# A change to a kernel

A Trainium2 kernel in raw Bass. Each change is traced through the code before it is run; then its result is given, and at the end why.

## The inputs

From the reference program:

~~~python
D_MODEL = 1024
BATCH = 1
SEQ = 512
DEPTH = 1
N_HEADS = 16
HEAD_DIM = 64
N_KV = 4
GROUP = N_HEADS // N_KV
ROPE_DIM = HEAD_DIM // 4
ROPE_THETA = 500000.0
CMP_BLOCK = 32
CMP_STRIDE = 16
CMP_HIDDEN = 4 * HEAD_DIM
SEL_BLOCK = 64
SEL_TOPK = 16
WINDOW = 512
Q_BLOCK = 128
CONV_DIM = D_MODEL
CONV_WIDTH = 31
D_FF = ((8 * D_MODEL // 3 + 255) // 256) * 256
EPS = 1e-6
SPLIT_SIZES = [N_HEADS * HEAD_DIM] + [N_KV * HEAD_DIM] * 6 + [3 * N_HEADS, CONV_DIM, CONV_DIM, D_MODEL, D_MODEL]
IN_COLS = sum(SPLIT_SIZES)
_first_inputs = first_inputs
_narrow_inputs = first_inputs
POOL_WINDOWS = (2, 4, 8, 16)
N_POOL_GROUPS = 4
POOL_WIDTH = D_MODEL // 2
POOL_GROUP = POOL_WIDTH // N_POOL_GROUPS
POOL_OUT_GROUP = D_MODEL // N_POOL_GROUPS
DN_HEADS = 8
DN_HEAD_DIM = 128
DN_WIDTH = DN_HEADS * DN_HEAD_DIM
CONV_K = 4
CHUNK = 64
D_FF_2 = 4 * D_MODEL
PLE_DIM = 256
LN_EPS = 1e-5
RMS_EPS = 1e-6
L2_EPS = 1e-6
DEEPNORM_ALPHA = (2.0 * DEPTH) ** 0.25
QKV_WIDTH = 3 * DN_WIDTH
def setup_inputs(seed=0):
    out = dict(first_inputs(seed))
    for name, value in second_inputs(seed + 1).items():
        if name != "x":
            out[name + "_2"] = value
    for name, value in third_inputs(seed + 2).items():
        if name != "x":
            out[name + "_3"] = value
    return out
def setup_inputs(seed=0):
    import zlib
    import numpy as np
    out = dict(_drawn_inputs(seed))
    spreads = {}
    factors = {'g_mix_3': 2.69, 'g_pe_3': 19.821, 'sinks_3': 4.763, 'rel_bias_3': 4.497}
    for name, (base, spread) in spreads.items():
        noise = np.random.default_rng([zlib.crc32(name.encode()), seed]).standard_normal(out[name].shape)
        drawn = base * np.exp(spread * noise) if base else spread * noise
        out[name] = __import__('jax').numpy.asarray(drawn.astype(out[name].dtype))
    for name, factor in factors.items():
        out[name] = (out[name] * factor).astype(out[name].dtype)
    return out
~~~

## The kernel

This version passes the check below. Parts that the changes do not touch are left out, as marked.

~~~python
import math
from contextlib import ExitStack
import numpy as np
import concourse.bass as bass
from concourse import mybir
F32 = mybir.dt.float32
F32R = mybir.dt.float32r
I32 = mybir.dt.int32
ALU = mybir.AluOpType
ACT = mybir.ActivationFunctionType
AX = mybir.AxisListType
P = 128
S = 512
D = 1024
KT = D // P
TT = S // P
# ... lines 17 to 30 stand in the diff
       + [(f"{n}_{q}_2", 8) for q in range(4) for n in ("up", "down")] + [("ple_2", 8)],
    3: [("qk_3", 12), ("kb_3", 1), ("v_3", 5), ("gate_a_3", 8), ("gate_b_3", 8), ("up_3", 8), ("w_o_3", 8)]
       + [(f"{n}_{q}_3", 8) for q in range(4) for n in ("up", "down")] + [("ple_3", 10)],
}
def plan(blocks):
    first, count, n = {}, {}, 0
# ... lines 37 to 85 left out
    first = (m % 2 == 1) & (k == m - 1)
# ... lines 87 to 99 left out
def build(nc, t, out, blocks=(1, 2, 3)):
    ctx = ExitStack()
    FIRST, COUNT, LAST, n_units = plan(blocks)
    with ctx:
# ... lines 104 to 107 left out
        psum = ctx.enter_context(nc.psum_tensor("bank", [P, 8 * 512], F32))
        bank = [psum[:, 512 * i:512 * i + 512] for i in range(8)]
        raw = sb("raw", [P, 2, 1024])
        w_hi = sb("w_hi", [P, 2, KT, P], F32R)
        w_lo = sb("w_lo", [P, 2, KT, P], F32R)
        X = sb("X", [P, KT, S])
        with nc.sbuf_tensor("act_f", [P, 4 * KT * S], F32) as act_f:
# ... lines 115 to 118 left out
        MASKS = 3 * P + TT * NC2 + 2 * NKV * NC2
        with nc.sbuf_tensor("big_r", [P, BIG], F32R) as big_r:
            pass
        big = sb("big", [P, BIG])
        cols = sb("cols", [P, N_COLS])
        cst = sb("cst", [P, N_CONSTS])
        tmp = sb("tmp", [P, 4, S])
        stat = sb("stat", [P, 2, S])
        edge = sb("edge", [P, 24])
        HI, LO = (act[:, 0, 0], act[:, 1, 0]), (act[:, 0, 1], act[:, 1, 1])
        EMB = big_r[:, 2 * P:2 * P + 4 * S].rearrange("p (x c t) -> p x c t", x=2, t=S)
        HI, LO = HI + (EMB[:, 0],), LO + (EMB[:, 1],)
        A, B, E = 0, 1, 2
        def col(block, name, i=0, n=1):
            return cols[:, bass.ds(COLS[block][0][name] + i, n)]
        def const(block, name, n=1, i=0):
            at = CONSTS[block][0][name] + i
            return cst[:, at:at + n]
        def edge_col(name, k):
            return edge[:, bass.ds(COLS[2][0][name] + k, 1)]
        ident, ones = const(1, "ident", 128), const(1, "ones", 128)
        IDENT_R, CAUSAL_R, CAUSAL_2R = big_r[:, 0:P], big_r[:, P:2 * P], big_r[:, P:3 * P]
        CMP_MASK_R = big_r[:, 3 * P:3 * P + TT * NC2]
        KC_R = big_r[:, 3 * P + TT * NC2:MASKS].rearrange("p (x g n) -> p x g n", x=2, g=NKV)
# ... lines 143 to 145 left out
        def score_tile(n):
            kw = (n % 4 + 1) * P
# ... lines 148 to 159 left out
        Z = region(KT * ZW).rearrange("p (c t) -> p c t", t=ZW)
        Z_OUT = Z[:, :, TAPS - 1:]
        QUERIES = big_r[:, at[0]:at[0] + 16 * S].rearrange("p (h t) -> p h t", t=S)
        QK = region(16 * S).rearrange("p (c t) -> p c t", t=S)
# ... lines 164 to 172 left out
        SCR = region(4 * S)
        COS, SIN = SCR[:, 0:S], SCR[:, S:2 * S]
# ... lines 175 to 179 left out
        VC_T = region(NKV * DH)
        O_TOK = region(2 * S).rearrange("p (b q n) -> p b q n", b=2, q=TT)
        CW2K = region(2 * P).rearrange("p (c d) -> p c d", c=2)
        CW2V = region(2 * DH).rearrange("p (c d) -> p c d", c=2)
        CST = region(4)
        CMP_FACTOR = region(8).rearrange("p (b q) -> p b q", b=2)
        MX = region(4).rearrange("p (b k) -> p b k", b=2)
# ... lines 187 to 192 stand in the diff
        QKV_T = QKV[:, :, PAD:]
        OUT2 = QKV_T[:, 16:24]
        Z_GATE, GATE_B2 = QKV_T[:, 0:8], QKV_T[:, 8:16]
# ... lines 196 to 198 left out
        U_POOL = region(4 * (S + 16)).rearrange("p (c t) -> p c t", t=S + 16)
# ... lines 200 to 240 left out
        w_loaded = [sem("w_loaded_even"), sem("w_loaded_odd")]
        w_hi_ready, w_lo_ready = sem("w_hi_ready"), sem("w_lo_ready")
        mm_done = sem("mm_done")
        act_read, dve_read = sem("act_read"), sem("dve_read")
# ... lines 245 to 249 left out
        pad_cleared, conv_tap, conv_done = sem("pad_cleared"), sem("conv_tap"), sem("conv_done")
        rope_table, swapped, roped = sem("rope_table"), sem("swapped"), sem("roped")
        pair_keys_in, x_back, out_stored = sem("pair_keys_in"), sem("x_back"), sem("out_stored")
        blocks_made, hidden_ready, cmp_sum, cmp_ready = (
            sem("blocks_made"), sem("hidden_ready"), sem("cmp_sum"), sem("cmp_ready"))
        qk_done, neg_ready, exp_done, tr_done, pt_act, pv_done, merged = (
            sem(n) for n in ("qk_done", "neg_ready", "exp_done", "tr_done", "pt_act", "pv_done", "merged"))
        pads_zero, combined, o_turned, gates_open, attn_gated = (
            sem(n) for n in ("pads_zero", "combined", "o_turned", "gates_open", "attn_gated"))
        raw_kept, q_hi_made, q_lo_made, k_hi_made, k_lo_made, kc_hi_made = (
# ... lines 260 to 271 left out
        rope_sin, o_read = sem("rope_sin"), sem("o_read")
        early_in, pivot_ready, pivot_made, shifted, eps_ready, eps_added = (
            sem(n) for n in ("early_in", "pivot_ready", "pivot_made", "shifted", "eps_ready", "eps_added"))
# ... lines 275 to 277 left out
        tok_tr, tok_kept = sem("tok_tr"), sem("tok_kept")
# ... lines 279 to 296 left out
            def add(self, k, n=1):
                self[k] = self[k] + n
                return self[k]
# ... lines 300 to 312 left out
        def _(pool):
            if 1 in blocks:
                pool.memset(Z[:, :, 0:TAPS - 1], 0.0).then_inc(pad_cleared, 1)
            def low_half(U, u):
                pool.wait_ge(w_hi_ready, U + 1)
                pool.tensor_tensor(w_lo[:, u], raw[:, u].rearrange("p (k n) -> p k n", k=KT),
                                   w_hi[:, u].bitcast(F32), ALU.subtract).then_inc(w_lo_ready, 1)
            def low_halves(a, b):
                with pool.Fori(a // 2, b // 2) as i:
                    for u in range(2):
                        low_half(2 * i + u, u)
            def decay_arguments(h):
# ... lines 325 to 332 left out
                pool.tensor_tensor(d, d, GC[:, :, h:h + 1].to_broadcast([P, TT, P]), ALU.subtract).then_inc(rb_step, 1)
                pool.wait_ge(rb_step, 3 * h + 1)
                pool.tensor_tensor(d, d, const(2, "mask", 128).unsqueeze(1).to_broadcast([P, TT, P]), ALU.add).then_inc(rb_step, 1)
# ... lines 336 to 339 left out
                                   ALU.add).then_inc(rb_masked, 1)
            if 2 not in blocks:
                low_halves(0, n_units)
# ... lines 343 to 349 stand in the diff
                decay_arguments(1)
                for h in range(1, 9):
                    if h < 8:
                        pool.wait_ge(qg_ready, h + 1)
                    low_half(heads + 2 * h, 0)
                    if h + 1 < 8:
                        decay_arguments(h + 1)
                    low_half(heads + 2 * h + 1, 1)
# ... lines 358 to 360 left out
                for n, zeros in enumerate((VP[:, 0::2, :, DH:P], VP[:, 1::2, :, 0:DH], VW[:, 0::2, :, DH:P], VW[:, 1::2, :, 0:DH])):
                    low_half(early + n, n % 2)
                    pool.memset(zeros, 0.0).then_inc(pads_zero, 1)
                low_halves(early + 4, late)
                pool.wait_ge(mm_done, FIRST["ple_2"] + 6)
                pool.wait_ge(w_lo_ready, late)
                for n, (rows, parity, tiles) in enumerate(((slice(DH, P), 0, slice(0, 4)), (slice(DH, P), 0, slice(5, 8, 2)),
                                                           (slice(0, DH), 1, slice(0, 4)), (slice(0, DH), 1, slice(5, 8, 2)))):
                    pool.memset(KEYS3[rows, parity, tiles], 0.0).then_inc(pads_zero, 1)
                    pool.wait_ge(pads_zero, 3 + 5 + n)
                low_halves(late, n_units)
        @block.scalar
        def _(a):
            c = Count()
            def link(ins):
                ins.then_inc(act_step, 1)
                a.wait_ge(act_step, c.add("step"))
# ... lines 378 to 383 left out
                    a.dma_start(cols[:], t["cols"][b - 1]).then_inc(params_in, 16)
            def split_hi(U, u):
# ... lines 386 to 391 stand in the diff
            def tables(name):
                a.preload_act_table_set(name)
            LOG_EXP, SIGMOID, SILU = "natural_log_exp_and_others", "sigmoid_and_others", "silu_and_others"
            def rstd(to=1, dst=None):
                a.wait_ge(var_ready, c.add("var"))
                link(a.activation(stat[:, 0], stat[:, 0], ACT.Ln))
                a.activation(stat[:, to] if dst is None else dst, stat[:, 0], ACT.Exp, scale=-0.5).then_inc(rstd_ready, 1)
            def shifted_rstd():
                a.wait_ge(mean_ready, 1 + c.add("shifted_mean"))
                a.activation(stat[:, 0], bank[6][:], ACT.Square, scale=1.0 / D).then_inc(delta_squared, 1)
# ... lines 402 to 405 left out
            def norm_out(gain, bias, dst, extra=None, between=lambda k: None):
                base = c["x_normed"]
                for k in range(KT):
                    a.wait_ge(x_scaled, base + k + 1)
                    if extra is None:
                        a.activation(HI[dst][:, k], X[:, k], ACT.Identity, bias=bias(k), scale=gain(k)).then_inc(hi_made, 1)
                    a.activation(X[:, k], X[:, k], ACT.Identity, bias=bias(k), scale=gain(k)).then_inc(x_normed, 1)
                    if extra is not None:
                        a.wait_ge(x_normed, base + k + 1)
# ... lines 415 to 430 left out
            def loop(name, epilogue=None, begun=False):
                first, n = FIRST[name], COUNT[name]
                def two(i, begun=False):
                    for u in range(2):
                        s = (first + u) % 2
                        if u or not begun:
                            split_hi(first + 2 * i + u + 1, 1 - s)
                        if epilogue:
                            epilogue(i, u, first + 2 * i + u, s)
# ... lines 440 to 443 left out
            def stage_with_operand(name, block, gain, dst, to=1):
                base, next_unit = c["dve_read"], FIRST[name] + KT + 1
# ... lines 446 to 458 left out
            def stage_with_shifted_sums(name):
                base = c["dve_read"]
                tables(LOG_EXP)
                for k in range(KT + 1):
                    if k < KT:
                        split_hi(FIRST[name] + k + 1, (FIRST[name] + k + 1) % 2)
                    if k:
                        j = k - 1
                        a.wait_ge(dve_read, base + j + 1)
                        if j:
                            a.wait_ge(eps_added, j)
                        a.activation(tmp[:, 0], X[:, j], ACT.Square, scale=math.sqrt(1e-5)).then_inc(eps_ready, 1)
                        a.wait_ge(shifted, j + 1)
                        if j >= 2:
                            a.wait_ge(sq_added, (KT - 1) * (c["sq"] // KT) + j - 1)
                        a.activation(tmp[:, 1], SHIFTED_1[:, j], ACT.Square).then_inc(sq_ready, 1)
# ... lines 475 to 486 stand in the diff
                        if k >= 2:
                            a.wait_ge(tok_tr, base + k - 1)
                        a.activation(stat[:, k % 2], bank[U % 2][:], func(k)).then_inc(act_read, 1)
                    if k >= 1:
                        a.wait_ge(tok_tr, base + k)
                        for to, which in dst(k - 1):
                            ins = a.copy(to, bank[6 + (k - 1) % 2].rearrange("p (q n) -> p q n", q=TT)[:, :, which])
                        ins.then_inc(tok_kept, 1)
                c.add("read", n if copied else 0)
                c.add("tok", n)
# ... lines 497 to 504 left out
            def scaled_gate(func):
                base = c["gate_scaled"]
                def epilogue(i, u, U, s):
                    if u == 0:
                        a.wait_ge(gate_scaled, base + i + 1)
                        a.activation(tmp[:, 2], tmp[:, 2], func).then_inc(act_read, 1)
                return epilogue
            def embedding_gates(b):
                base, scaled = c["added"], c["gate_scaled"]
# ... lines 514 to 552 left out
            def block_1():
# ... lines 554 to 557 left out
                a.wait_ge(w_loaded[0], 16)
                a.copy(w_hi[:, 0].rearrange("p k n -> p (k n)"), raw[:, 0]).then_inc(w_hi_ready, 1)
                rstd(dst=bank[7][:])
                for k in range(KT):
                    a.wait_ge(full_made, k + 1)
                    a.copy(HI[A][:, k], QK[:, k]).then_inc(hi_made, 1)
                    if k == 1:
                        split_hi(1, 1)
                gated("conv_gate", ACT.Sigmoid, True)
                split_hi(FIRST["qk"] + 1, (FIRST["qk"] + 1) % 2)
                a.wait_ge(rope_table, 1)
# ... lines 569 to 598 stand in the diff
                        a.wait_ge(q_lo_made, min(8 - 2 * c, 7))
                    for h in (2 * c, 2 * c + 1):
                        hi, _, raw_q = query_parts(h)
                        ins = a.copy(hi, raw_q)
                    ins.then_inc(q_hi_made, 1)
                def keys_high(g):
                    for j in range(2):
                        for half in range(2):
# ... lines 607 to 627 stand in the diff
                def keep_gate(p, at):
                    a.wait_ge(mm_done, FA + p + 1)
                    a.copy(GA[:, p], at).then_inc(act_read, 1)
                for p in range(2):
                    split_hi(FA + p + 1, (FA + p + 1) % 2)
# ... lines 633 to 636 left out
                def silus(first, end, base):
                    tables(SILU)
                    for k in range(first, end):
                        a.wait_ge(centered, base + KT + k + 1)
                        if k >= 2:
                            a.wait_ge(lo_made, KT + k - 1)
                        a.activation(tmp[:, k % 2], Z_OUT[:, k], ACT.Silu, bias=col(1, "conv_nb", k),
                                     scale=col(1, "conv_ng", k)).then_inc(full_made, 1)
                def exps(n):
                    b, kw = n % 2, (n % 4 + 1) * P
# ... lines 647 to 654 left out
                def keep_pt(n):
# ... lines 656 to 659 left out
                    kw = (qt + 1) * P
# ... lines 661 to 682 left out
                base = c["centered"]
# ... lines 684 to 1035 left out
        def _(v):
            c = Count()
            def link(ins):
                ins.then_inc(dve_step, 1)
                v.wait_ge(dve_step, c.add("step"))
# ... lines 1041 to 1231 left out
            def scaled_operands(name, dst):
                first, n = FIRST[name], COUNT[name] // 2
                reads, used, made = c["act_read"], c["dve_read"], c["made"]
                with v.Fori(0, n) as i:
# ... lines 1236 to 1244 left out
                    hi = HI[dst][:, bass.ds(i, 1), :].rearrange("p a t -> p (a t)")
                    lo = LO[dst][:, bass.ds(i, 1), :].rearrange("p a t -> p (a t)")
# ... lines 1247 to 1253 left out
            def block_1():
# ... lines 1255 to 1276 left out
                parts = [6.28125, 0.0019340515136718750]
# ... lines 1278 to 1281 left out
                def conv_gate(i):
                    g = 2 * i + 1
                    v.wait_ge(act_read, i + 1)
                    v.wait_ge(mm_done, FIRST["conv_gate"] + g + 1)
                    v.tensor_tensor(Z_OUT[:, i], bank[1][:], tmp[:, 2], ALU.mult).then_inc(dve_read, 1)
                def conv_taps(first, end, acc_of):
                    for n in range(first, end):
                        i, j, b = n // (2 * TAPS), n % (2 * TAPS) // 2, n % 2
                        k = 2 * i + b
                        src, acc, w = Z[:, k, j:j + S], acc_of(b), col(1, "conv_w", TAPS * k + j)
                        if j:
                            v.wait_ge(conv_tap, 2 * (TAPS - 1) * i + 2 * j + b - 1)
                        else:
                            v.wait_ge(dve_read, k + 1)
                            if i:
                                v.wait_ge(conv_done, 2 * i + b - 1)
                        if j == 0:
                            v.tensor_scalar(acc, src, w, col(1, "conv_b", k), ALU.mult, ALU.add).then_inc(conv_tap, 1)
                        elif j < TAPS - 1:
                            v.scalar_tensor_tensor(acc, src, w, acc, ALU.mult, ALU.add).then_inc(conv_tap, 1)
                        else:
                            v.scalar_tensor_tensor(src, src, w, acc, ALU.mult, ALU.add).then_inc(conv_done, 1)
                in_psum = lambda b: bank[4 + b][:]
                def last_taps(k, first, end, acc):
                    for j in range(first, end):
# ... lines 1307 to 1312 stand in the diff
                            v.scalar_tensor_tensor(acc, src, w, acc, ALU.mult, ALU.add).then_inc(conv_tap, 1)
                        else:
                            v.scalar_tensor_tensor(src, src, w, acc, ALU.mult, ALU.add).then_inc(conv_done, 1)
                EARLY, PER_GATE = KT * TAPS * 3 // 4, 13
                for i in range(KT):
                    conv_gate(i)
                    if i == 1:
                        v.wait_ge(pad_cleared, 1)
# ... lines 1321 to 1355 stand in the diff
                for i in range(8):
                    v.wait_ge(q_hi_made, i + 1)
                    for h in (14 - 2 * i, 15 - 2 * i):
# ... lines 1359 to 1365 stand in the diff
                for dst, name, width in ((IDENT_R, "ident", P), (CAUSAL_R, "causal", P), (CAUSAL_2R[:, P:], "causal", P),
                                         (CMP_MASK_R.rearrange("p (q n) -> p q n", q=TT)[:, :, 0:NCMP], "cmp_mask", TT * NCMP)):
                    src = const(1, name, width)
                    v.tensor_copy(dst, src if width == P else src.rearrange("p (q n) -> p q n", q=TT)).then_inc(masks_made, 1)
                v.wait_ge(kc_hi_made, 1)
                v.tensor_tensor(KC_R[:, 1, :, 0:NCMP], bank[6][:, 0:124].rearrange("p (g n) -> p g n", g=NKV),
                                KC_R[:, 0, :, 0:NCMP].bitcast(F32), ALU.subtract).then_inc(cmp_ready, 1)
                for g in range(NKV):
                    for j in range(2):
                        for half in range(2):
                            own = key_half(g, 0, j, g % 2).bitcast(F32)
                            v.wait_ge(k_hi_made, 4 * g + 2 * j + 2)
                            v.tensor_tensor(key_half(g, 1, j, half), key_raw(g, j), own, ALU.subtract).then_inc(k_lo_made, 1)
# ... lines 1379 to 1397 left out
                def compressed_shift(h):
# ... lines 1399 to 1403 left out
                    v.tensor_tensor(PC[:, :, 0:NCMP], sc, per_row(CST), ALU.subtract).then_inc(c_shifted, 1)
                def compressed_sum(h):
                    to = CMP_FACTOR[:, h % 2]
                    v.wait_ge(c_exp, h + 1)
                    link(v.tensor_reduce(to, PC[:, :, 0:NCMP], AX.X, ALU.add))
                    link(v.reciprocal(to, to))
                    link(v.tensor_tensor(to, to, V_TOK[:, 4, :, h:h + 1].rearrange("p q a -> p (q a)"), ALU.mult))
# ... lines 1411 to 1417 stand in the diff
                compressed_sum(0)
                for n in range(N + 3):
                    if n >= 3:
                        combine(n - 3)
                    if n + 1 < N:
                        maxima(n + 1)
                    if n % 4 == 1 and n // 4 + 1 < NH:
# ... lines 1425 to 1432 stand in the diff
                v.wait_ge(o_read, 8)
                v.wait_ge(conv_done, KT)
# ... lines 1435 to 1438 left out
                for k in range(KT):
                    v.tensor_tensor(Z_OUT[:, k], Z_OUT[:, k], stat[:, 1], ALU.mult).then_inc(centered, 1)
# ... lines 1441 to 1444 left out
                with v.Fori(0, 4) as i:
                    for u in range(2):
                        n = 2 * i + u
                        z = Z[:, bass.ds(n, 1), TAPS - 1:].rearrange("p a t -> p (a t)")
                        hi = HI[A][:, bass.ds(n, 1), :].rearrange("p a t -> p (a t)")
                        lo = LO[A][:, bass.ds(n, 1), :].rearrange("p a t -> p (a t)")
                        g = GA[:, bass.ds(n, 1), :].rearrange("p a t -> p (a t)")
                        v.tensor_tensor(g, g, TURNED[:, bass.ds(n, 1), :].rearrange("p a t -> p (a t)"), ALU.mult).then_inc(attn_gated, 1)
# ... lines 1453 to 1476 left out
            def squared_relu(name, dst, scaled=False):
# ... lines 1478 to 1480 left out
                with v.Fori(0, 4) as i:
                    for u in range(2):
# ... lines 1483 to 1497 left out
                        hi = HI[dst][:, bass.ds(n, 1), :].rearrange("p a t -> p (a t)")
                        lo = LO[dst][:, bass.ds(n, 1), :].rearrange("p a t -> p (a t)")
# ... lines 1500 to 1905 left out
        def _(pe):
            c = Count()
            def three(o, l_hi, l_lo, r_hi, r_lo, start, stop):
                pe.matmul(o, l_hi, r_hi, start=start, stop=False)
                pe.matmul(o, l_hi, r_lo, start=False, stop=False)
                return pe.matmul(o, l_lo, r_hi, start=False, stop=stop)
# ... lines 1912 to 1917 left out
            def unit(U, s, dst, nk=KT, made=None, before_last=None, to=None):
                pe.wait_ge(w_lo_ready, U + 1)
                for k in range(nk):
                    if before_last and k == nk - 1:
                        before_last()
                    if made is not None:
                        pe.wait_ge(lo_made, made + k + 1)
                    ins = three(bank[s if to is None else to][:], w_hi[:, s, k], w_lo[:, s, k], HI[dst][:, k], LO[dst][:, k],
                                k == 0, k == nk - 1)
                ins.then_inc(mm_done, 1)
            def banks_free():
                pe.wait_ge(act_read, c["act_read"])
                pe.wait_ge(dve_read, c["dve_read"])
                if c["gate_scaled"]:
                    pe.wait_ge(gate_scaled, c["gate_scaled"])
# ... lines 1933 to 1972 left out
            def pivot(ready, value, src):
                def begin():
# ... lines 1975 to 1977 left out
            def single(name, reader, dst, nk=KT, fresh=False, pivot=None, paired=False):
                first, key = FIRST[name], "act_read" if reader is act_read else "dve_read"
                base = c[key]
                banks_free()
                def two(i, before_last=None):
                    for u in range(2):
                        pe.wait_ge(reader, base + 2 * i + (u - 1 if base + u else 0))
                        unit(first + 2 * i + u, (first + u) % 2, dst, nk, c["made"] if fresh and u == 0 else None,
                             before_last if u else None)
                begin = 0
                if pivot is not None:
                    two(0, pivot)
                    begin = 1
                if paired:
                    pair_fresh(name, dst)
                    begin = 1
                with pe.Fori(begin, COUNT[name] // 2) as i:
                    two(i)
                c.add(key, COUNT[name])
                if fresh:
                    c.add("made", nk)
            def pairs(name, even=0, odd=0, fresh=None):
# ... lines 2000 to 2002 left out
                def two(i):
                    pe.wait_ge(act_read, abase + i)
                    unit(first + 2 * i, first % 2, even, made=c["made"] if fresh == even else None)
                    pe.wait_ge(dve_read, dbase + i)
                    unit(first + 2 * i + 1, (first + 1) % 2, odd, made=c["made"] if fresh == odd != even else None)
# ... lines 2008 to 2015 left out
            def token_major(name, n, between=lambda k: None, reader=act_read):
                tok, key = c["tok"], "act_read" if reader is act_read else "dve_read"
                for k in range(n + 1):
                    if k < n:
                        U = FIRST[name] + k
                        pe.wait_ge(reader, c[key] + max(k - 1, 0))
                        unit(U, U % 2, A)
                        between(k)
                    if k >= 1:
                        pe.wait_ge(reader, c[key] + k)
                        if tok + k > 2:
                            pe.wait_ge(tok_kept, tok + k - 2)
                        for q in range(TT):
                            ins = pe.transpose(bank[6 + (k - 1) % 2][:, q * P:q * P + P], stat[:, (k - 1) % 2, q * P:q * P + P], ident)
                        ins.then_inc(tok_tr, 1)
                c.add(key, n)
                c.add("tok", n)
            def block_1():
                pe.wait_ge(early_in, 32)
# ... lines 2035 to 2067 stand in the diff
                        ins = pe.matmul(bank[7][0:NCMP, g * DH:(g + 1) * DH], HID[:, 1, mt, g * NCMP:(g + 1) * NCMP], CW2V[:, mt],
                                        start=mt == 0, stop=mt == 1)
                ins.then_inc(cmp_sum, 1)
                FA = FIRST["attn_gate"]
                banks_free()
                for p in range(2):
                    unit(FA + p, (FA + p) % 2, A)
# ... lines 2075 to 2127 left out
                def values(n):
# ... lines 2129 to 2139 left out
                    pe.matmul(o[:, 2], PCT[:, h % 2, qt * P:qt * P + P], VC_T[:, g * DH:(g + 1) * DH],
                              start=True, stop=True).then_inc(pv_done, 1)
                def turn_heads(hp):
                    pe.wait_ge(combined, 8 * hp + 8)
                    for q in range(TT):
                        ins = pe.transpose(bank[3][:, q * P:q * P + P], O_TOK[:, hp % 2, q], ident)
                    ins.then_inc(o_turned, 1)
                pe.wait_ge(act_read, c["act_read"] + 2)
# ... lines 2148 to 2153 stand in the diff
                for n in range(N + 2):
                    if n < 6 * KT:
                        gate_filler(n)
                    if 1 <= n <= N:
                        transposes(n - 1)
                    if n + 1 < N:
                        scores(n + 1)
                    if n % 4 == 0 and n // 4 + 1 < NH:
# ... lines 2162 to 2421 left out
            def block_3():
# ... lines 2423 to 2532 left out
                first, base = FIRST["up_3"], c["dve_read"]
# ... lines 2534 to 2557 left out
def units(w):
    K, N = w.shape
    n = -(-N // P)
    u = np.zeros((n, P, KT, P), np.float32)
    w = np.pad(w, ((0, 0), (0, n * P - N)))
    u[:, :, 0:K // P] = w.reshape(K // P, P, n, P).transpose(2, 1, 0, 3)
    return u.reshape(n, P, KT * P)
def interleave(*parts):
    return np.stack(parts, 1).reshape(-1, P, KT * P)
def embedding_units(gate, proj):
    four = proj.reshape(2, P, 2, 4, P).transpose(2, 1, 3, 0, 4).reshape(2, 1, P, KT * P)
    g = units(gate)
    return four[0], four[1], g
def vec(v):
    return np.asarray(v).reshape(-1, P).T
def stream_1(z):
# ... lines 2574 to 2582 stand in the diff
        parts.append(units(z["w_ffn_down"][a:b]))
    return parts
def stream_2(z):
    w = z["w_in_2"][0]
    edges = np.cumsum([0, D // 2, 3 * D, D, 16, D, D])
    pool, qkv, gz, ba, ga, gb = [units(w[:, a:b]) for a, b in zip(edges[:-1], edges[1:])]
    pw = z["pool_w_2"][0].reshape(4, P, 2, P).transpose(1, 0, 2, 3).reshape(1, P, KT * P)
    first, second, gates = embedding_units(z["ple_gate_w_2"][0], z["ple_proj_w_2"][0])
    parts = [pool, ba, qkv, pw, interleave(gz, gb), ga, units(z["w_out_2"][0]), first, second]
# ... lines 2592 to 2594 left out
def stream_3(z):
# ... lines 2596 to 2599 left out
    parts = [qa, ka, qb, kb, va, vb, ga, gb, up, units(z["w_o_3"][0])]
    for q in range(4):
        parts += [units(z["w_ff1_3"][0][:, q * D:(q + 1) * D]), units(z["w_ff2_3"][0][q * D:(q + 1) * D])]
    first, second, gates = embedding_units(z["w_pg_3"][0], z["w_pe_3"][0])
# ... lines 2604 to 2626 left out
def arrays_of(z, blocks=(1, 2, 3)):
    w2 = z["cmp_k_w2"].reshape(2, P, DH).transpose(1, 0, 2)
    parts = [u for b in blocks for u in {1: stream_1, 2: stream_2, 3: stream_3}[b](z)]
# ... lines 2630 to 2632 left out
    return {
        "w": np.concatenate(parts + [np.zeros((n, P, KT * P), np.float32)]),
        "cols": columns(z),
        "consts": constants(),
        "x": features_first(z["x"]),
        "p2": features_first(z["p_2"]),
        "p3": features_first(z["p_3"]),
# ... lines 2640 to 2645 stand in the diff
def bucket_of_distance():
    dist = 255 - np.arange(384)
    safe = np.maximum(dist, 1).astype(np.float32)
# ... lines 2649 to 2662 left out
~~~

## The check

Each version is built for the chip and then run in the instruction-level simulator with its race detector on. The run must end, and the outputs must be finite and agree with the reference within bounds. A version can fail by a data race, a semaphore race, a deadlock, NaN or inf, wrong values, a read of memory that it has not written, or a refusal by the build. The simulator fills memory that was never written with NaN and refuses most reads of bytes that still belong to an earlier tile.

## Change 1, to the kernel above

~~~diff
--- before.py
+++ after.py
@@ -17,14 +17,14 @@
 NH, DH, NKV = 16, 64, 4
 GROUP = NH // NKV
 TAPS = 31
-ROPED = [12, 13, 10, 11, 8, 9, 0, 1, 2, 3, 4, 5, 6, 7]
-SWAPS = ((2, 3, 4), (5, 6, 7), (8, 9), (10, 11), (12, 13))
+QK_ORDER = [12, 13, 14, 15, 8, 9, 10, 11, 0, 1, 2, 3, 4, 5, 6, 7]
+ROPED = [n for n in QK_ORDER if n < 14]
 NCMP = 31
 DFF1 = 2816
 NSLICE1 = DFF1 // P
 NEG = -1.0e30
 PLANS = {
-    1: [("conv_gate", 16), ("qk", 16), ("token_major", 5), ("compress", 8), ("attn_gate", 8), ("conv_merge_gate", 8), ("conv_out", 8),
+    1: [("conv_gate", 16), ("qk", 16), ("token_major", 5), ("compress", 4), ("attn_gate", 8), ("conv_merge_gate", 8), ("conv_out", 8),
         ("attn_out", 8),
         ("ffn_up_0", 16), ("ffn_down_0", 8), ("ffn_up_1", 16), ("ffn_down_1", 8), ("ffn_up_2", 12), ("ffn_down_2", 8)],
     2: [("pool_in", 4), ("beta_a", 1), ("qkv", 24), ("pool_w", 1), ("z_gate_b", 16), ("gate_a_2", 8), ("w_out_2", 8), ("proj_2", 2)]
@@ -187,6 +187,9 @@
         SUMS = region(8).rearrange("p (b k) -> p b k", b=4)
         FACTOR = region(2)
         HID = stat.rearrange("p a t -> p (a t)")[:, 0:4 * 124].rearrange("p (m c n) -> p m c n", m=2, c=2)
+        HID_T = stat[0:124, 1].rearrange("p (m n) -> p m n", m=2)
+        BLOCKS = act_f[:, 2 * KT * S:2 * KT * S + 4 * 8 * 124].rearrange("p (m c g n) -> p m c g n", m=2, c=16, g=NKV)
+        CW1K = act_f[:, 3 * KT * S:4 * KT * S].rearrange("p (c n) -> p c n", n=256)
         at[0] = 0
         PAD = 3
         QKV = region(24 * (S + PAD)).rearrange("p (c t) -> p c t", t=S + PAD)
@@ -343,7 +346,14 @@
             else:
                 heads, end = FIRST["pool_w"], FIRST["pool_w"] + 18
                 assert heads % 2 == 0
-                low_halves(0, heads)
+                whole, rest = FIRST["compress"], FIRST["attn_gate"]
+                low_halves(0, whole - 1)
+                low_half(whole - 1, 0)
+                for U in range(whole, rest):
+                    pool.wait_ge(mm_done, U + 1)
+                    pool.memset(w_lo[:, U % 2, 0, U - whole:U - whole + 1].bitcast(F32), 0.0).then_inc(w_lo_ready, 1)
+                low_half(rest, 1)
+                low_halves(rest + 1, heads)
                 low_half(heads, 0)
                 decay_arguments(0)
                 low_half(heads + 1, 1)
@@ -386,6 +396,10 @@
                 a.wait_ge(w_loaded[u], (U - u) * 8 + 16)
                 a.wait_ge(mm_done, U - 1)
                 a.copy(w_hi[:, u].rearrange("p k n -> p (k n)"), raw[:, u]).then_inc(w_hi_ready, 1)
+            def pass_hi(U, u):
+                a.wait_ge(mm_done, min(U - 1, FIRST["compress"]))
+                n = U - FIRST["compress"]
+                a.copy(w_hi[:, u, 0, n:n + 1], ident[:, 0:1]).then_inc(w_hi_ready, 1)
             def split_rest(done):
                 for U in range(done, n_units):
                     split_hi(U, U % 2)
@@ -475,12 +489,12 @@
                 c.add("sq", KT)
                 c.add("shifted", KT)
                 c.add("dve_read", KT)
-            def token_major(name, n, dst, func=lambda k: ACT.Copy, between=lambda k: None, copied=True):
+            def token_major(name, n, dst, func=lambda k: ACT.Copy, between=lambda k: None, copied=True, whole=False):
                 base = c["tok"]
                 for k in range(n + 1):
                     if k < n:
                         U = FIRST[name] + k
-                        split_hi(U + 1, (U + 1) % 2)
+                        (pass_hi if whole and k == n - 1 else split_hi)(U + 1, (U + 1) % 2)
                         between(k)
                     if k < n and copied:
                         a.wait_ge(mm_done, U + 1)
@@ -569,30 +583,27 @@
                 link(a.activation(COS, SIN, ACT.Abs))
                 a.activation(SIN, SIN, ACT.Sin).then_inc(rope_table, 1)
                 a.activation(COS, COS, ACT.Sin, bias=const(1, "half_pi"), scale=-1.0).then_inc(rope_table, 1)
-                def keep_qk(begin, end, scale):
-                    first = FIRST["qk"]
-                    def two(i, begun=False):
-                        for u in range(2):
-                            U, s = first + 2 * i + u, (first + u) % 2
-                            if u or not begun:
-                                split_hi(U + 1, 1 - s)
-                            a.wait_ge(mm_done, U + 1)
-                            a.activation(QK[:, bass.ds(2 * i + u, 1), :].rearrange("p a t -> p (a t)"), bank[s][:], ACT.Copy,
-                                         scale=scale).then_inc(act_read, 1)
-                    if begin == 0:
-                        two(0, True)
-                    with a.Fori(max(begin, 1), end) as i:
-                        two(i)
-                keep_qk(0, 4, DH ** -0.5)
-                keep_qk(4, 8, 1.0)
+                a.copy(bank[7][:], COS).then_inc(rope_table, 1)
+                def keys_weights(n):
+                    a.dma_start(CW1K[:, 4 * n:4 * n + 4].rearrange("p c n -> p (c n)"), t["cw1k"][:, 1024 * n:1024 * n + 1024])\
+                     .then_inc(early_in, 16)
+                def pairs_of_positions(m, g):
+                    src = QK[(g % 2) * DH:(g % 2) * DH + DH, 12 + 2 * m + g // 2, :]
+                    a.dma_start(X[0:DH, 4 * m + g, :], src).then_inc(pair_keys_in, 16)
+                    a.dma_start(X[DH:P, 4 * m + g, 0:S - 1], src[:, 1:S]).then_inc(pair_keys_in, 16)
+                for j, chunk in enumerate(QK_ORDER):
+                    U = FIRST["qk"] + j
+                    if j:
+                        split_hi(U + 1, (U + 1) % 2)
+                    a.wait_ge(mm_done, U + 1)
+                    a.activation(QK[:, chunk], bank[U % 2][:], ACT.Copy, scale=DH ** -0.5 if chunk < 8 else 1.0).then_inc(act_read, 1)
+                    if 4 <= j < 8:
+                        a.wait_ge(roped, 2)
+                        for g in (2 * (j % 2), 2 * (j % 2) + 1):
+                            pairs_of_positions((j - 4) // 2, g)
+                    if j >= 8 and j % 2 == 0:
+                        keys_weights((j - 8) // 2)
                 c.add("read", 16)
-                def pairs_of_positions():
-                    a.wait_ge(roped, 2)
-                    for m in range(2):
-                        for g in range(NKV):
-                            src = QK[(g % 2) * DH:(g % 2) * DH + DH, 12 + 2 * m + g // 2, :]
-                            a.dma_start(X[0:DH, 4 * m + g, :], src).then_inc(pair_keys_in, 16)
-                            a.dma_start(X[DH:P, 4 * m + g, 0:S - 1], src[:, 1:S]).then_inc(pair_keys_in, 16)
                 def query_high(c):
                     a.wait_ge(raw_kept, 2)
                     if c <= 3:
@@ -607,21 +618,32 @@
                             a.copy(key_half(g, 0, j, half), key_raw(g, j)).then_inc(k_hi_made, 1)
                 tables(SIGMOID)
                 token_major("token_major", 5, lambda k: [(V_TOK[:, k], slice(0, P))],
-                            lambda k: ACT.Sigmoid if k == 4 else ACT.Copy, lambda k: pairs_of_positions() if k == 0 else None)
+                            lambda k: ACT.Sigmoid if k == 4 else ACT.Copy,
+                            lambda k: [query_high(n) for n in ((), (), (7, 6), (5, 4), (3, 2))[k]], whole=True)
                 tables(SILU)
-                for k in range(8):
-                    U = FIRST["compress"] + k
-                    split_hi(U + 1, (U + 1) % 2)
-                    if k % 2:
-                        m, mt = k // 4, k // 2 % 2
-                        a.wait_ge(mm_done, U + 1)
-                        a.activation(HID[:, m, mt], bank[2 + k // 2][:, 0:124], ACT.Silu).then_inc(hidden_ready, 1)
-                    query_high(7 - k)
+                def hidden_by_position(m):
+                    a.activation(HID_T[:, m], bank[6 + m][0:124, 0:256], ACT.Silu).then_inc(hidden_ready, 1)
+                def hidden_turned(m):
+                    a.copy(HID[:, m].rearrange("p c n -> p (c n)"), bank[2 + m][:, 0:248]).then_inc(hidden_ready, 1)
+                FC = FIRST["compress"]
+                for k in range(1, 4):
+                    pass_hi(FC + k, (FC + k) % 2)
+                query_high(1)
+                query_high(0)
+                a.wait_ge(cmp_sum, 1)
+                hidden_by_position(0)
+                a.wait_ge(cmp_sum, 2)
+                hidden_turned(0)
+                a.wait_ge(pads_zero, 3)
+                a.wait_ge(cmp_sum, 3)
+                a.copy(KC_R[:, 0, :, 0:NCMP], bank[6][:, 0:124].rearrange("p (g n) -> p g n", g=NKV)).then_inc(kc_hi_made, 1)
+                a.wait_ge(mm_done, FC + 4)
+                hidden_by_position(1)
+                split_hi(FC + 4, FC % 2)
+                a.wait_ge(cmp_sum, 4)
+                hidden_turned(1)
                 tables(LOG_EXP)
-                a.wait_ge(pads_zero, 3)
-                a.wait_ge(cmp_sum, 1)
-                a.copy(KC_R[:, 0, :, 0:NCMP], bank[6][:, 0:124].rearrange("p (g n) -> p g n", g=NKV)).then_inc(kc_hi_made, 1)
-                a.wait_ge(cmp_sum, 2)
+                a.wait_ge(cmp_sum, 5)
                 a.copy(VC_T[0:NCMP, :], bank[7][0:NCMP, 0:NKV * DH]).then_inc(cmp_ready, 1)
                 FA = FIRST["attn_gate"]
                 a.wait_ge(blocks_made, 4)
@@ -1307,6 +1329,8 @@
                         src, w = Z[:, k, j:j + S], col(1, "conv_w", TAPS * k + j)
                         if j:
                             v.wait_ge(conv_tap, (TAPS - 1) * k + j)
+                        else:
+                            v.wait_ge(conv_done, k)
                         if j == 0:
                             v.tensor_scalar(acc, src, w, col(1, "conv_b", k), ALU.mult, ALU.add).then_inc(conv_tap, 1)
                         elif j < TAPS - 1:
@@ -1321,35 +1345,35 @@
                     if 1 <= i < KT - 1:
                         conv_taps(PER_GATE * (i - 1), PER_GATE * i, in_psum)
                 c.add("dve_read", 8)
-                conv_taps(PER_GATE * (KT - 2), EARLY, in_psum)
-                v.wait_ge(rope_table, 3)
-                link(v.tensor_scalar(SIN, SIN, const(1, "rope_s"), None, ALU.mult))
-                def blocks_with_positions(m):
-                    full = tmp[:, 2:4].rearrange("p a t -> p (a t)")[:, 0:8 * 124]
+                taken = PER_GATE * (KT - 2)
+                def blocks_with_positions(m, half):
                     v.wait_ge(pair_keys_in, 16 * 16)
-                    for half in range(2):
-                        for j in range(8):
-                            at_j = 2 * (8 * half + j)
-                            ins = v.tensor_scalar(full.rearrange("p (c g n) -> p c g n", c=8, g=NKV)[:, j],
-                                                  X[:, 4 * m:4 * m + 4, at_j:at_j + 16 * 30 + 1:16],
-                                                  col(1, "cmp_pos", 16 * m + 8 * half + j), None, ALU.add)
-                        link(ins)
-                        at_c = 2048 * m + 8 * half * 124
-                        hi = HI[B].rearrange("p c t -> p (c t)")[:, at_c:at_c + 8 * 124]
-                        lo = LO[B].rearrange("p c t -> p (c t)")[:, at_c:at_c + 8 * 124]
-                        link(v.tensor_copy(hi, full))
-                        v.tensor_tensor(lo, full, hi.bitcast(F32), ALU.subtract).then_inc(blocks_made, 1)
-                        v.wait_ge(blocks_made, 2 * m + half + 1)
-                for k, chunk in enumerate(ROPED):
+                    for j in range(8 * half, 8 * half + 8):
+                        ins = v.tensor_scalar(BLOCKS[:, m, j], X[:, 4 * m:4 * m + 4, 2 * j:2 * j + 16 * 30 + 1:16],
+                                              col(1, "cmp_pos", 16 * m + j), None, ALU.add)
+                    ins.then_inc(blocks_made, 1)
+                    v.wait_ge(blocks_made, 2 * m + half + 1)
+                def rope(k):
+                    chunk, swapped_k = ROPED[k], bank[2 + k % 2][:]
                     v.wait_ge(swapped, k + 1)
-                    v.tensor_tensor(tmp[:, k % 2], bank[2 + k % 2][:], SIN, ALU.mult).then_inc(rope_sin, 1)
-                    link(v.tensor_tensor(QK[:, chunk], QK[:, chunk], COS, ALU.mult))
+                    v.tensor_tensor(swapped_k, swapped_k, SIN, ALU.mult).then_inc(rope_sin, 1)
+                    link(v.tensor_tensor(QK[:, chunk], QK[:, chunk], bank[7][:] if k < 12 else COS, ALU.mult))
                     v.wait_ge(rope_sin, k + 1)
-                    v.tensor_tensor(QK[:, chunk], QK[:, chunk], tmp[:, k % 2], ALU.add).then_inc(roped, 1)
-                    if k == 7:
-                        blocks_with_positions(0)
-                    if k == 11:
-                        blocks_with_positions(1)
+                    v.tensor_tensor(QK[:, chunk], QK[:, chunk], swapped_k, ALU.add).then_inc(roped, 1)
+                for j in range(16):
+                    if j == 1:
+                        v.wait_ge(rope_table, 4)
+                        link(v.tensor_scalar(SIN, SIN, const(1, "rope_s"), None, ALU.mult))
+                    with_rope = j >= 2 and QK_ORDER[j - 2] < 14
+                    if with_rope:
+                        rope(ROPED.index(QK_ORDER[j - 2]))
+                    if 10 <= j < 14:
+                        blocks_with_positions((j - 10) // 2, j % 2)
+                    n = 7 - 3 * with_rope - 4 * (10 <= j < 14)
+                    conv_taps(taken, taken + n, in_psum)
+                    taken += n
+                rope(12)
+                rope(13)
                 v.tensor_copy(K_RAW, QK[:, 8:12]).then_inc(raw_kept, 1)
                 v.tensor_copy(Q_RAW, QK[:, 0]).then_inc(raw_kept, 1)
                 v.wait_ge(raw_kept, 2)
@@ -1359,7 +1383,9 @@
                         hi, lo, raw_q = query_parts(h)
                         ins = v.tensor_tensor(lo, raw_q, hi.bitcast(F32), ALU.subtract)
                     ins.then_inc(q_lo_made, 1)
-                    last_taps(KT - 2, 4 * i, min(4 * i + 4, TAPS), tmp[:, 0])
+                    n = -(-(EARLY - taken) // (8 - i))
+                    conv_taps(taken, taken + n, in_psum)
+                    taken += n
                 v.wait_ge(tok_kept, 5)
                 for q in range(TT):
                     link(v.tensor_scalar(V_TOK[:, 4, q, 0:NH], V_TOK[:, 4, q, 0:NH], const(1, "cmp_valid", 1, q), None, ALU.mult))
@@ -1411,7 +1437,7 @@
                 def keep_heads(hp):
                     v.wait_ge(o_turned, hp + 1)
                     v.tensor_copy(TURNED[:, hp], bank[3]).then_inc(o_read, 1)
-                N = NH * TT
+                N, taken = NH * TT, 0
                 v.wait_ge(pads_zero, 3)
                 compressed_shift(0)
                 maxima(0)
@@ -1425,8 +1451,10 @@
                         compressed_shift(n // 4 + 1)
                     if n % 4 == 3 and n // 4 + 1 < NH:
                         compressed_sum(n // 4 + 1)
-                    if n < TAPS:
-                        last_taps(KT - 1, n, n + 1, stat[:, 1])
+                    if n < 48:
+                        for j in range(taken, taken + 1 + (n % 4 == 0) + (n in (2, 6))):
+                            last_taps(KT - 2 + j // TAPS, j % TAPS, j % TAPS + 1, stat[:, 1])
+                        taken = j + 1
                     if n >= 12 and (n - 12) % 8 == 0:
                         keep_heads((n - 12) // 8)
                 keep_heads(7)
@@ -2035,33 +2063,53 @@
                 sum_squares()
                 pairs("conv_gate")
                 pe.wait_ge(params_in, c.add("params", 16 * 5))
-                single("qk", act_read, A)
-                banks_free()
                 def swap(k):
                     if k >= 2:
                         pe.wait_ge(roped, k - 1)
                     pe.matmul(bank[2 + k % 2][:], const(1, "swap", 128), QK[:, ROPED[k]], start=True, stop=True).then_inc(swapped, 1)
-                swap(0)
-                swap(1)
-                token_major("token_major", 5, lambda k: [swap(n) for n in SWAPS[k]])
+                first, base = FIRST["qk"], c["act_read"]
+                banks_free()
+                for j in range(16):
+                    pe.wait_ge(act_read, base + max(j - 1, 0))
+                    unit(first + j, (first + j) % 2, A)
+                    if j and QK_ORDER[j - 1] < 14:
+                        pe.wait_ge(act_read, base + j)
+                        swap(ROPED.index(QK_ORDER[j - 1]))
+                c.add("act_read", 16)
+                token_major("token_major", 5, lambda k: swap(13) if k == 0 else None)
+                def turn_hidden(m):
+                    for mt in range(2):
+                        ins = pe.transpose(bank[2 + m][:, mt * 124:(mt + 1) * 124], HID_T[:, m, mt * P:mt * P + P], ident[0:124, 0:124])
+                    ins.then_inc(cmp_sum, 1)
+                def one_chunk(m, n, w):
+                    if n % 8 == 0:
+                        pe.wait_ge(blocks_made, 2 * m + n // 8 + 1)
+                    return pe.matmul(bank[6 + m][0:124, 0:256], BLOCKS[:, m, n].rearrange("p g n -> p (g n)"), w,
+                                     start=n == 0, stop=n == 15)
+                def values_part(k):
+                    U = FIRST["compress"] + k
+                    pe.wait_ge(w_loaded[U % 2], (U - U % 2) * 8 + 16)
+                    for n in range(4):
+                        ins = one_chunk(1, 4 * k + n, raw[:, U % 2, 256 * n:256 * n + 256])
+                    ins.then_inc(mm_done, 1)
+                pe.wait_ge(tok_kept, 5)
+                values_part(0)
+                values_part(1)
+                pe.wait_ge(early_in, 32 + 64)
+                for n in range(16):
+                    ins = one_chunk(0, n, CW1K[:, n])
+                ins.then_inc(cmp_sum, 1)
+                values_part(2)
                 pe.wait_ge(roped, 14)
-                pe.wait_ge(conv_done, KT * 3 // 4)
-                for k in range(8):
-                    U = FIRST["compress"] + k
-                    s, m, half = U % 2, k // 4, k % 2
-                    pe.wait_ge(w_lo_ready, U + 1)
-                    pe.wait_ge(blocks_made, 2 * m + half + 1)
-                    for kt in range(KT):
-                        at_c = 2048 * m + (8 * half + kt) * 124
-                        hi = HI[B].rearrange("p c t -> p (c t)")[:, at_c:at_c + 124]
-                        lo = LO[B].rearrange("p c t -> p (c t)")[:, at_c:at_c + 124]
-                        ins = three(bank[2 + k // 2][:, 0:124], w_hi[:, s, kt], w_lo[:, s, kt], hi, lo,
-                                    half == 0 and kt == 0, half == 1 and kt == KT - 1)
-                    ins.then_inc(mm_done, 1)
+                pe.wait_ge(hidden_ready, 1)
+                turn_hidden(0)
+                values_part(3)
                 pe.wait_ge(hidden_ready, 2)
                 for mt in range(2):
                     ins = pe.matmul(bank[6][:, 0:124], CW2K[:, mt], HID[:, 0, mt], start=mt == 0, stop=mt == 1)
                 ins.then_inc(cmp_sum, 1)
+                pe.wait_ge(hidden_ready, 3)
+                turn_hidden(1)
                 pe.wait_ge(hidden_ready, 4)
                 for g in range(NKV):
                     for mt in range(2):
@@ -2148,6 +2196,7 @@
                 pe.wait_ge(tok_kept, 5)
                 pe.wait_ge(masks_made, 4)
                 pe.wait_ge(q_lo_made, 8)
+                pe.wait_ge(conv_done, KT * 3 // 4)
                 N = NH * TT
                 compressed_scores(0)
                 scores(0)
@@ -2574,9 +2623,8 @@
     w = z["w_in"]
     edges = np.cumsum([0] + [NH * DH] + [NKV * DH] * 6 + [3 * NH] + [D] * 4)
     q, kc, vc, ks, vs, kw, vw, ng, ua, ub, ga, gc = [units(w[:, a:b]) for a, b in zip(edges[:-1], edges[1:])]
-    parts = [interleave(ub, ua), q, ks, kw, kc, vc, vs, vw, ng]
-    for w1 in (z["cmp_k_w1"], z["cmp_v_w1"]):
-        parts.append(interleave(units(w1[0:D]), units(w1[D:2 * D])))
+    parts = [interleave(ub, ua), kc, vc, ks, kw, q, vs, vw, ng]
+    parts.append(np.asarray(z["cmp_v_w1"]).reshape(4, 4, P, 256).transpose(0, 2, 1, 3).reshape(4, P, KT * P))
     parts += [ga, gc, units(z["w_conv_out"]), units(z["w_out"])]
     for a, b in ((0, D), (D, 2 * D), (2 * D, DFF1)):
         parts.append(interleave(units(z["w_ffn_gate"][:, a:b]), units(z["w_ffn_up"][:, a:b])))
@@ -2640,6 +2688,7 @@
         "pos": np.ascontiguousarray(np.broadcast_to(z["positions"].reshape(1, S), (P, S))),
         "cw2k": np.ascontiguousarray(np.concatenate([w2, w2], 2)),
         "cw2v": np.ascontiguousarray(z["cmp_v_w2"].reshape(2, P, DH).transpose(1, 0, 2)),
+        "cw1k": np.ascontiguousarray(z["cmp_k_w1"].reshape(16, P, 256).transpose(1, 0, 2).reshape(P, 4096)),
         "rel": np.ascontiguousarray(z["rel_bias_3"]),
         "bucket": bucket_of_distance(),
     }
~~~

### Trace

Step 1. Hunks in order.
- Constants: `QK_ORDER`, `ROPED`; `compress` goes from 8 units to 4.
- New views `HID_T` (stat), `BLOCKS` (third quarter of act_f), `CW1K` (fourth quarter).
- Pool: units of `compress` get a `memset` of one `w_lo` column each.
- ACT: `pass_hi`; `token_major(whole=)`; bank 7 gets a copy of `COS`; the QK loop is unrolled with DMAs; hidden layers move to banks 6/7 and 2/3.
- DVE: in-PSUM rope, `BLOCKS`, spread taps, `last_taps` on k=6,7 in `stat[:, 1]`.
- PE: swaps inside the qk loop, `values_part`, `turn_hidden`, a `conv_done` wait before attention.
- Host: weight order, `cmp_v_w1` layout, `cw1k`.

Step 2. Unit numbering. conv_gate 0, qk 16, token_major 32, compress 37, attn_gate 41. Block 1 now has 141 units, and pool_w begins at 141+29 = 170, which is even, so the assert holds. Pool runs 0..35, then 36 in slot 0, then 37..40, then 41 in slot 1, then from 42. Slots match U % 2 throughout.

Step 3. Does each w semaphore keep its count? `pass_hi` runs for 37 (last trip of token_major) and 38, 39, 40, so `w_hi_ready` reaches 41; `split_hi(41, 1)` makes 42, which `low_half(41, 1)` awaits. Pool's four memsets bring `w_lo_ready` from 37 to 41. Each memset waits `mm_done >= U + 1`, thus after `values_part` has read `raw[:, U % 2]`. The loader's own waits are left out; with a wait on `w_lo_ready` they would release the slot only after PE. `pass_hi(38)` waits `mm_done` 37, after unit 36 has read slot 0. The counts agree.

Step 4. Is there a cycle between ACT and PE around token_major? ACT at k=2 enters `query_high(7)`, waiting `raw_kept` 2. DVE needs `rope(13)`, which needs `swapped` 14, which PE issues in `between(0)`. That precedes. `query_high(3)` needs `q_lo_made` 2, met from c=7 and 6. In compress, `values_part(2)` needs unit 39 loaded in slot 1, after memset 37, after `mm_done` 38, already given. `values_part(3)` waits for `hidden_ready` 1 first, which ACT gives after `cmp_sum` 1. No cycle.

Step 5. Rope tables. DVE waits `rope_table` 4: one earlier increment, SIN, COS, and the bank 7 copy. The ACT lines are:
`link(a.activation(COS, SIN, ACT.Abs))`
`a.activation(SIN, SIN, ACT.Sin).then_inc(rope_table, 1)`
`a.activation(COS, COS, ACT.Sin, bias=..., scale=-1.0).then_inc(rope_table, 1)`
`a.copy(bank[7][:], COS).then_inc(rope_table, 1)`
The third writes `COS` (512 columns of SCR), and the fourth reads the same 512 columns. Does anything make ACT wait between them? The increment goes to `rope_table`, yet no `a.wait_ge(rope_table, 3)` stands before the copy; the two lines adjoin in the printed hunk. The wait on `rope_table` 1 comes before all of them. DVE's wait for 4 protects DVE alone.

Step 6. Would queue order on ACT close it? ScalarE starts instructions in FIFO order, but start order does not make the previous output visible. The Trainium skill's VectorE page measures stale same-engine reads without a semaphore, a ScalarE accumulator output used as the next operand included, and says the vendor's compiler treats a same-engine read-after-write as needing one. The code keeps that rule: `rstd` links its `Ln` before the `Exp`, the `Abs` is linked before the `Sin` on `COS`, and `norm_out` waits `x_normed` before reading X again. The copy breaks it. It is a read-after-write on SBUF with no ordering edge, on every schedule.

Step 7. Other bank 7 uses. Ropes with k < 12 read bank 7. PE next writes bank 7 in token_major's second transpose, after `swap(13)` waited `roped` 12. Ordered. Each DVE instruction there has one PSUM input (`swapped_k` with SIN, or QK with bank 7), which is legal.

Step 8. Rope loop. At j=2, `QK_ORDER[0]` = 12 gives rope 0; j=4 and 5 meet 14 and 15, no rope; j=15 gives chunk 5, k=11; `rope(12)` and `rope(13)` follow with COS. Taps: start 78; n = 7,7,4,4,7,7,4,4,4,4,0,0,0,0,4,4 adds 60, giving 138. The remaining 48 split as six over eight trips, reaching 186 = EARLY. `conv_done` then reaches 6, as PE awaits.

Step 9. Pair DMAs for m=1 read chunks 14 and 15, written by ACT at j=2,3. Is their completion known at j=6? ACT waits mm_done 23; PE's unit 22 waited `act_read` base+5, covering j=0..4. Ordered. For chunks 12 and 13, `roped` 2 serves.

Step 10. `BLOCKS` takes 2·16·124 = 3968 of 4096 words; `CW1K` takes 16·256 = 4096. They do not meet. PE waits `early_in` 32+64, four DMAs of 16 besides the first two. The output is [124, 256] fp32, 1 KiB, within a bank.

Step 11. Late taps: 48 trips, plus 12 for n % 4 == 0, plus 2, make 62 = 2·31, ending at k=7, j=30. `last_taps` at j=0 now waits `conv_done` k, which protects the accumulator when moving to k=7.

Step 12. Weighing. Counts, order and the slot protocol hold as far as printed. The certain fault is the unguarded `a.copy(bank[7][:], COS)` directly behind the instruction that writes `COS`. It lies early in block 1, before the blocks and compression, so the race detector should meet it first. Forecast: a data race on `COS`.

Verdict before the run: it fails with a data race (chance of passing: 7 in 100).

### Result

The version failed with a data race.

~~~text
RaceCondition: Single-core race (core 0)
READ(big) without proper synchronization with prior op WRITE(big) which is Activation instruction #56, but this READ is only synchronized with Activation instructions through #54.
Prior Instruction I-448 : ACT Activation out=[dt.float32@big_set+15856:[[21592, 128], [1, 512]]] in=[dt.float32@big_set+15856:[[21592, 128], [1, 512]], dt.float32@cst_set+642:[[1553, 128], [1, 1]], -1, 0] func=ActivationFunctionType.Sin  update:S[rope_table]++1
Current Instruction I-449 : ACT TensorCopy out=[dt.float32@bank_set+3584:[[4096, 128], [1, 512]]] in=[dt.float32@big_set+15856:[[21592, 128], [1, 512]]]  update:S[rope_table]++1
~~~

## Trying a fix

Steps 5 and 6 found this fault. The WRITE at `big_set+15856` is I-448, Activation #56, the `Sin` into `COS`; the READ is I-449, the copy into bank 7, synchronized only through #54. The repair tried here makes ACT wait for `rope_table` 3 between them.

~~~diff
--- before.py
+++ after.py
@@ -584,4 +584,5 @@
                 a.activation(SIN, SIN, ACT.Sin).then_inc(rope_table, 1)
                 a.activation(COS, COS, ACT.Sin, bias=const(1, "half_pi"), scale=-1.0).then_inc(rope_table, 1)
+                a.wait_ge(rope_table, 3)
                 a.copy(bank[7][:], COS).then_inc(rope_table, 1)
                 def keys_weights(n):
~~~

The first increment and the two `Sin` increments make 3, so the wait holds the copy until `COS` is written. The copy still brings the count to the 4 that DVE awaits, and ACT waits on nothing later, so no cycle arises. The remaining risk is a second fault behind this one: the loader's waits, other users of `early_in` and the regions over `CW1K` are left out. The printed counts and bank uses agree, so a pass is likelier than not. Chance of passing: 77 in 100.

The patched version passed the check.

The run confirms that ACT's wait for `rope_table` 3 removes the race, and it met no second fault. The patch cures the fault: the copy now follows the completed write of `COS`. It takes back nothing of the change and gives up only the freedom to start that copy earlier. The count of 3 rests on a first increment in left-out lines, which the run bears out. The patched version was not run on a chip.

## Why change 1 failed

The deciding rule is that a read on the same engine needs a semaphore edge, direct or through other instructions, to the write, or an explicit drain between the two; the code's own `link` habit shows the first. Before the change ACT did not copy `COS`, and DVE, its reader, waited for `rope_table` 3.

The Trainium skill's VectorE page measures stale reads on VectorE pairs and for a ScalarE accumulator used as the next `scale`. The copy here is another pair, and it was not tried on a chip, so harm on a chip is possible but not settled.

The trace in hindsight. The forecast before the first run was right. Steps 5 and 6 decided it and hold: step 5 found no wait on ACT between the write and the copy, and step 6 refused to take queue order as completion.

Steps 3 and 4 rested on the loader's left-out waits. The patched version adds only one wait, so its passing run settles those doubts for the simulator, as it does for the orders argued in steps 7 to 11. The trace named no second fault, and the run met none.

To carry over. When a change adds a read of a buffer behind its writer on the same engine, look for a wait of that engine between the two, on the writer's increment or on one that is ordered after it. A later consumer's wait on another engine does not order the read.
